# A change to a kernel

A Trainium2 kernel in raw Bass. Each change is traced through the code before it is run; then its result is given, and at the end why.

## The inputs

From the reference program:

~~~python
D_MODEL = 1024
BATCH = 1
SEQ = 512
DEPTH = 2
DEC_BATCH = 8
DEC_SEQ = 8
PAST_LEN = 1024
PAGE_SIZE = 128
N_A = DEPTH // 2
N_B = DEPTH - N_A
DN_HEADS = 6
DN_DK = 128
DN_DV = 128
DN_CONV = 4
DN_CHUNK = 64
DN_QKV = DN_HEADS * (2 * DN_DK + DN_DV)
DN_WIDTH = DN_HEADS * DN_DV
SB_HEADS = 12
SB_DH = 64
SB_WIDTH = SB_HEADS * SB_DH
SB_BIAS_INIT = -9.0
Q_BLOCK = 128
N_MEM = 256
MEM_HEADS = 4
MEM_DH = 64
MEM_WIDTH = MEM_HEADS * MEM_DH
D_FF = 2816
FFN_CONV = 3
EPS = 1e-6
A_DN_COLS = DN_QKV + DN_WIDTH + 2 * DN_HEADS
A_IN_COLS = A_DN_COLS + MEM_WIDTH
A_MIX = DN_WIDTH + MEM_WIDTH
B_IN_COLS = SB_WIDTH + MEM_WIDTH
B_MIX = SB_WIDTH + MEM_WIDTH
kernel_name = "yoco_deltanet_stickbreaking_decoder_step"
~~~

The reference program's inputs, by name, type and shape:

~~~text
x_prompt: float32 [1, 512, 1024]
x_sample: float32 [8, 8, 1024]
mem_prompt: float32 [1, 256, 1024]
cache_k: float32 [80, 128, 12, 64]
cache_v: float32 [80, 128, 12, 64]
page_table: int32 [8, 8]
cache_mem_k: float32 [2, 8, 256, 4, 64]
cache_mem_v: float32 [2, 8, 256, 4, 64]
state_dn: float32 [1, 8, 6, 128, 128]
state_dn_conv: float32 [1, 8, 3, 2304]
state_ffn_conv: float32 [2, 8, 2, 5632]
norm_mix_pre: float32 [2, 1024]
norm_mix_post: float32 [2, 1024]
norm_ffn_pre: float32 [2, 1024]
norm_ffn_post: float32 [2, 1024]
w_in_a: float32 [1, 1024, 3340]
w_out_a: float32 [1, 1024, 1024]
dn_conv_w: float32 [1, 4, 2304]
dn_a_log: float32 [1, 6]
dn_dt_bias: float32 [1, 6]
dn_o_gain: float32 [1, 128]
kv_norm: float32 [1024]
w_kv: float32 [1024, 1536]
w_in_b: float32 [1, 1024, 1024]
w_out_b: float32 [1, 1024, 1024]
sb_bias: float32 [1, 12]
mem_norm: float32 [2, 1024]
w_mem_kv: float32 [2, 1024, 512]
ffn_w_up: float32 [2, 1024, 5632]
ffn_conv_w: float32 [2, 3, 5632]
ffn_conv_b: float32 [2, 5632]
ffn_w_down: float32 [2, 2816, 1024]
~~~

## The kernel

This version passes the check below. Parts that the changes do not touch are left out, as marked.

~~~python
from contextlib import ExitStack
import numpy as np
import concourse.bass as bass
from concourse import mybir
from concourse.alu_op_type import AluOpType as ALU
ACT = mybir.ActivationFunctionType
F32 = mybir.dt.float32
F32R = mybir.dt.float32r
I32 = mybir.dt.int32
AX_X = mybir.AxisListType.X
P = 128
D_MODEL = 1024
KD = D_MODEL // P
SEQ = 512
DEC_B, DEC_T = 8, 8
NS = DEC_B * DEC_T
NT = SEQ + NS
# ... lines 18 to 20 left out
DN_TAPS, FF_TAPS = 4, 3
FF = 2816 // P
SB_H, DH = 12, 64
SBC = SB_H * DH // P
MEMC = 2
N_MEM = 256
# ... lines 27 to 36 left out
NCH = SEQ // P
# ... lines 38 to 41 left out
LEVELS_S = 3
class Steps:
    def __init__(self, sem, names):
        self.sem, self.names, self.n, self.next = sem, names, len(names), 0
    def mark(self, name):
        assert self.names[self.next % self.n] == name, (name, self.names[self.next % self.n])
        self.next += 1
        return 1
    def at(self, name, turn=0):
        return (turn + 1) * self.n + self.names.index(name) + 1
    def skip(self, eng, turn, *names):
        for name in names:
            self.mark(name)
        before = self.at(names[0], turn) - 1
        if before:
            eng.wait_ge(self.sem, before)
        eng.sem_inc(self.sem, len(names))
# ... lines 59 to 78 left out
UNIT_PLAN = [("mem0", 4), ("mem1", 4), ("in_a", QKV + DN_H + MEMC), ("out_a", KD), ("up0", 2 * FF), ("down0", 3 * KD),
             ("k", SBC), ("v", SBC), ("in_b", SBC + MEMC), ("out_b", KD), ("up1", 2 * FF), ("down1", 3 * KD)]
UNITS = dict(UNIT_PLAN)
# ... lines 82 to 86 left out
UNIT0, SPLIT0, X0 = {}, {}, {}
_u = _s = 0
for _name, _n in UNIT_PLAN:
    UNIT0[_name], SPLIT0[_name] = _u, _s
# ... lines 91 to 104 left out
def build(nc, d):
    with ExitStack() as ctx:
        def sb(name, *shape, dt=F32):
            return ctx.enter_context(nc.sbuf_tensor(name, list(shape), dt))
        def sem(name):
            return ctx.enter_context(nc.semaphore(name))
        PB = ctx.enter_context(nc.psum_tensor("PB", [P, 8, 512], F32))
        hT = sb("hT", P, KD, NT)
        at = nc.sbuf_base
        arena = sb("arena", P, ARENA)
        BIG, MIX, XN = (QKV + DN_H), (QKV + DN_H) + KD, (QKV + DN_H) + 2 * KD
        big = arena[:, 0:BIG * NT]
        allv = arena[:, 0:CH * NT].rearrange("p (c n) -> p c n", n=NT)
        mixT, xnT = allv[:, BIG:MIX, :], allv[:, MIX:XN, :]
# ... lines 119 to 123 left out
        mkv = sb("mkv", P, 2, 2, 2, N_MEM)
        mq = sb("mq", P, MEMC, NT)
        qmblk = sb("qmblk", P, MEMC, DEC_B, 4 * DEC_T)
# ... lines 127 to 139 left out
        tok = sb("tok", P, 9, NCH + 1, DN_H)
        small = sb("small", P, 48)
# ... lines 142 to 144 left out
        ones, ident = common[:, 0:P], common[:, P:2 * P]
# ... lines 146 to 155 left out
        PLACE = {"in_a": (Z, R, M), "out_a": (M, R, M), "k": (U, R, M), "in_b": (A, Z, A), "out_b": (M, R, M)}
        for layer in range(2):
            PLACE[f"up{layer}"] = (M, R, M)
            PLACE[f"down{layer}"] = (slice(0, FF), slice(FF, 2 * FF), slice(0, FF))
        AHEAD = 6
        hi_row = [0, 1, *range(18, FF), *range(2, 18)]
        parts = {(p.start, p.stop): nc.alloc_sbuf_tensor_at(f"parts{p.start}_{p.stop}", [P, p.stop - p.start, NT], F32R,
                                                            offset=at + 4 * NT * p.start)
                 for p in (A, R, M, Z, slice(0, FF), slice(FF, 2 * FF))}
        PLACE["v"] = PLACE["k"]
        PLACE = {n: (allv[:, x, :], parts[h.start, h.stop], parts[lo.start, lo.stop]) for n, (x, h, lo) in PLACE.items()}
# ... lines 167 to 173 stand in the diff
        o += 2 * (SEQ + 3)
        raws = kvr[:, o:o + 2 * DEC_B * 11].rearrange("p (a b n) -> p a b n", a=2, b=DEC_B)
        o += 2 * DEC_B * 11
        acc = kvr[:, o:o + 2 * NT].rearrange("p (a n) -> p a n", a=2)
        o += 2 * NT
        gate = kvr[:, o:o + NT]
        kvT = kvr[:, 0:SBC * NT].rearrange("p (c n) -> p c n", c=SBC)
        o = SBC * NT
        vtok = kvr[:, o:o + NCH * SBC * P].rearrange("p (t n) -> p t n", t=NCH)
        o += NCH * SBC * P
# ... lines 184 to 186 left out
        unit_done, evacuated = sem("unit_done"), sem("evacuated")
        mem_loaded, loaded, consts_b = sem("mem_loaded"), sem("loaded"), sem("consts_b")
        sq_ready, sq_summed, rstd_ready, normed = sem("sq_ready"), sem("sq_summed"), sem("rstd_ready"), sem("normed")
        post_sq, post_added, post_summed, scaled = sem("post_sq"), sem("post_added"), sem("post_summed"), sem("scaled")
        tapped = sem("tapped")
        dve_own, act_own, pool_own = sem("dve_own"), sem("act_own"), sem("pool_own")
# ... lines 193 to 200 left out
        mem_in = [sem("mem_in0"), sem("mem_in1")]
        hid = sem("hid")
        n_stored = [0]
        def store(eng, out, src):
            eng.dma_start(out, src).then_inc(stored, 16)
            n_stored[0] += 16
        class Own:
            def __init__(self, s):
                self.sem, self.value = s, 0
            def inc(self):
                self.value += 1
                return 1
        dv, ac, po = Own(dve_own), Own(act_own), Own(pool_own)
# ... lines 214 to 239 left out
        G = range(2)
# ... lines 241 to 244 left out
        def steps(prefix, table):
            return {e: Steps(sem(f"{prefix}_{e}"), names.split()) for e, names in table.items()}
# ... lines 247 to 283 left out
        dn_s = steps("dns", dn_table(LEVELS_S, True))
# ... lines 285 to 289 left out
        def pe_busy(bank_, n):
            for _ in range(n):
                nc.tensor.matmul(PB[:, bank_, 0:2 * P], ones, common[:, :], start=True, stop=True)
# ... lines 293 to 305 left out
        def act_exp(act, dst, n, last):
            last.then_inc(ac.sem, ac.inc())
            act.wait_ge(ac.sem, ac.value)
            nc.scalar.activation(dst[:, 0:n], dst[:, 0:n], ACT.Exp, scale=-0.5).then_inc(rstd_ready, 1)
        def act_stats(act, name, src, n=NT):
            for k in range(KD):
                if k >= 2:
                    act.wait_ge(sq_summed, squares[name] + k - 1)
                nc.scalar.activation(sq[:, k % 2, 0:n], src[:, k, 0:n], ACT.Square).then_inc(sq_ready, 1)
# ... lines 315 to 320 left out
        def dve_apply(dve, stat_name, name, src, dst, n=NT):
# ... lines 322 to 392 left out
        def dve_residual(dve, name, last_unit, then=None):
            src = downv if name.startswith("ffn") else outv
# ... lines 395 to 529 left out
        def act_evac(act, name, place, count, first=0, scale=1.0, func=ACT.Copy, split=True, split_end=True):
            u0 = UNIT0[name] + first
            def turn(i, ahead):
                for k in range(2):
                    act.wait_ge(unit_done, 2 * i + (u0 + k + 1))
                    for dst, src in place(i, k):
                        last = nc.scalar.activation(dst, src, func, scale=scale)
                    last.then_inc(evacuated, 1)
                    if ahead:
                        act_hi(act, name, i, k, first + 2)
# ... lines 540 to 626 left out
        def act_ffn(act, layer, ahead):
            name = f"up{layer}"
            u0, cb, wts = UNIT0[name], conv_base[name], ffw[:, layer, :, :]
            def turn(i):
                for k in range(2):
                    act_hi(act, name, i, k, 2)
                    act.wait_ge(evacuated, 2 * i + (u0 + k + 1))
                    act.wait_ge(pads_ready, 2 * i + (cb + k + 1))
                    act.wait_ge(y_ready, i + (cb // 2 + 1))
                    w = scalar_of(wts, 2 * i + k, 0)
                    nc.scalar.activation(acc[:, k, 0:SEQ], rawp[:, k, 0:SEQ], ACT.Copy, scale=w)
                    nc.scalar.activation(acc[:, k, SEQ:NT].rearrange("p (b t) -> p b t", b=DEC_B), raws[:, k, :, 0:DEC_T],
                                         ACT.Copy, scale=w).then_inc(tapped, 1)
                act.wait_ge(conv_done, 2 * i + (cb + 3))
                nc.scalar.activation(gate, acc[:, 0, :], ACT.Gelu_apprx_tanh,
                                     bias=scalar_of(wts, 2 * i, FF_TAPS)).then_inc(gated, 2)
# ... lines 643 to 646 left out
        def dve_ffn(dve, layer, ahead):
# ... lines 648 to 652 left out
            def turn(i):
                for k in range(2):
                    dve.wait_ge(unit_done, 2 * i + (u0 + k + 1))
                    dve.wait_ge(tail_kept, 2 * i + (cb + k + 1))
                    nc.vector.tensor_tensor(rawp[:, k, pad:pad + HALF], PB[:, k, 0:HALF], rstd_in[:, 0:HALF], ALU.mult)
                    nc.vector.tensor_tensor(rawp[:, k, pad + HALF:pad + SEQ], PB[:, 2 + k, 0:SEQ - HALF],
                                            rstd_in[:, HALF:SEQ], ALU.mult)
                    nc.vector.tensor_tensor(raws[:, k, :, pad:pad + DEC_T],
                                            PB[:, 2 + k, SEQ - HALF:HALF].rearrange("p (b t) -> p b t", b=DEC_B),
                                            rstd_in[:, SEQ:NT].rearrange("p (b t) -> p b t", b=DEC_B),
                                            ALU.mult).then_inc(evacuated, 1)
                    dve_lo(dve, name, i, k, 2)
                    dve.wait_ge(tapped, 2 * i + (tb + k + 1))
                    for tap in range(1, FF_TAPS):
                        w = scalar_of(wts, 2 * i + k, tap)
                        xp, xs = rawp[:, k, tap:tap + SEQ], raws[:, k, :, tap:tap + DEC_T]
                        ap_, as_ = acc[:, k, 0:SEQ], acc[:, k, SEQ:NT].rearrange("p (b t) -> p b t", b=DEC_B)
                        if tap > 1:
                            dve.wait_ge(dv.sem, 2 * i + (base + k + 1))
                        nc.vector.scalar_tensor_tensor(out=ap_, in0=xp, scalar=w, in1=ap_, op0=ALU.mult, op1=ALU.add)
                        last = nc.vector.scalar_tensor_tensor(out=as_, in0=xs, scalar=w, in1=as_, op0=ALU.mult, op1=ALU.add)
                        last.then_inc(dv.sem if tap == 1 else conv_done, 1)
                dve.wait_ge(gated, 2 * i + (cb + 3))
                dve.wait_ge(conv_done, 2 * i + (cb + 4))
                nc.vector.scalar_tensor_tensor(out=row(bigv, i), in0=acc[:, 1, :], scalar=scalar_of(wts, 2 * i + 1, FF_TAPS),
                                               in1=gate, op0=ALU.add, op1=ALU.mult).then_inc(y_ready, 1)
# ... lines 679 to 952 left out
        def dn_act(act, s, c, before, levels, T, sample, cols):
# ... lines 954 to 962 left out
            for g in G:
                wait("pe", f"ss{g}")
                nc.scalar.activation(heads(rq, g, P, T), bank(g, P, T), ACT.Ln, bias=epsc).then_inc(S_, mark(f"lq{g}"))
                nc.scalar.activation(heads(rk, g, P, T), bank(2 + g, P, T), ACT.Ln, bias=epsc).then_inc(S_, mark(f"lk{g}"))
            for g in G:
                wait("act", f"lk{g}")
                nc.scalar.activation(heads(rq, g, P, T), heads(rq, g, P, T), ACT.Exp, scale=-0.5).then_inc(S_, mark(f"rq{g}"))
                nc.scalar.activation(heads(rk, g, P, T), heads(rk, g, P, T), ACT.Exp, scale=-0.5).then_inc(S_, mark(f"rk{g}"))
            for g in G:
                wait("pe", f"gb{g}")
                nc.scalar.activation(heads(eg, g, P, T), bank(4 + g, P, T), ACT.Exp).then_inc(S_, mark(f"eg{g}"))
            for g in G:
                wait("dve", f"ga{g}2")
                nc.scalar.activation(heads(gamT, g, T, T), heads(gamT, g, T, T), ACT.Exp).then_inc(S_, mark(f"ga{g}"))
            for g in G:
                wait("pe", f"t0{g}")
                nc.scalar.activation(heads(Tm, g, T, T), bank(g, T, T), ACT.Copy).then_inc(S_, mark(f"t0{g}"))
            for l in range(1, levels):
                for g in G:
                    wait("pe", f"m{l}_{g}")
                    nc.scalar.activation(heads(M1, g, T, T), bank(g, T, T), ACT.Copy).then_inc(S_, mark(f"m{l}_{g}"))
            if not sample:
                for g in G:
                    wait("pe", f"wt{g}")
                    nc.scalar.activation(heads(WTn, g, P, T), bank(g, P, T), ACT.Copy, scale=-1.0).then_inc(S_, mark(f"wt{g}"))
                for g in G:
                    wait("pe", f"vn{g}")
                    nc.scalar.activation(heads(vnew, g, T, P), bank(2 + g, T, P), ACT.Copy).then_inc(S_, mark(f"vn{g}"))
            else:
                for h in range(DN_H):
                    wait("pe", "wt1" if h == 0 else f"vn{h - 1}")
                    nc.scalar.activation(WTd, bank(h // 3, P, T)[:, h % 3, :].rearrange("p (b t) -> p b t", b=DEC_B),
                                         ACT.Copy, scale=-1.0).then_inc(S_, mark(f"wt{h}"))
                    wait("pe", f"vn{h}")
                    nc.scalar.activation(vnew[0:T, h, :], PB[0:T, 2 + h % 2, 0:P], ACT.Copy).then_inc(S_, mark(f"vn{h}"))
# ... lines 998 to 1000 left out
            for g in G:
                wait("pe", f"os{g}")
                nc.scalar.activation(heads(ro, g, P, T), bank(g, P, T), ACT.Ln, bias=epsc, scale=1.0 / P).then_inc(S_, mark(f"ol{g}"))
            for g in G:
                wait("act", f"ol{g}")
                nc.scalar.activation(heads(ro, g, P, T), heads(ro, g, P, T), ACT.Exp, scale=-0.5).then_inc(S_, mark(f"or{g}"))
        def dn_dve(dve, s, c, before, levels, T, sample, cols, out):
# ... lines 1008 to 1063 left out
            else:
                for h in range(DN_H):
# ... lines 1066 to 1072 left out
                    nc.vector.tensor_tensor(S8[h % 2], S8[h % 2],
                                            eg[:, h, DEC_T - 1:T:DEC_T].unsqueeze(2).to_broadcast([P, DEC_B, P]),
# ... lines 1075 to 1086 left out
        def dn_pool(pool, s, c, before, levels, T, sample, vcols):
# ... lines 1088 to 1093 left out
            def six(m, i):
                return (m.unsqueeze(1).to_broadcast([T, DN_H, T]), tile_of(i, T, ct, 0, DN_H).unsqueeze(2).to_broadcast([T, DN_H, T]))
            a, b = six(cum, 1)
            nc.gpsimd.tensor_tensor(ug[0:T, :, 0:T], a, b, ALU.mult).then_inc(S_, mark("ug"))
            a, b = six(ident[0:T, 0:T], 0)
            nc.gpsimd.tensor_tensor(ib[0:T, :, 0:T], a, b, ALU.mult).then_inc(S_, mark("ib"))
            nc.gpsimd.tensor_copy(vst[:, :, 0:T], vcols).then_inc(S_, mark("vst"))
            for l in range(levels):
                if l == 0:
                    wait("dve", "lb1")
                elif l == 1:
# ... lines 1105 to 1107 left out
                nc.gpsimd.tensor_tensor(BT[0:T, :, 0:T], LT[0:T, :, 0:T],
                                        levelm[l][0:T, 0:T].unsqueeze(1).to_broadcast([T, DN_H, T]),
# ... lines 1110 to 1113 left out
        def dn_cols(c):
            def f(part, g):
                r = bigv[:, DN_H * part + 3 * g:DN_H * part + 3 * g + 3, :]
                return r[:, :, SEQ:NT] if isinstance(c, int) else r[:, :, bass.ds(c * P, P)]
            return f
        def dn_run(eng, e, fn, extra):
            eng.sem_inc(dn_p[e].sem, dn_p[e].n)
            eng.sem_inc(dn_s[e].sem, dn_s[e].n)
# ... lines 1122 to 1242 stand in the diff
                    src = PB[64 * e:64 * e + 64, 6, :].rearrange("p (g f b x) -> p g f b x", g=2, f=MEMC, b=4)
# ... lines 1244 to 1278 stand in the diff
                                          mixT[64 * e:64 * e + 64, 0:SBC, SEQ:NT].rearrange("p c (b t) -> p c b t", b=DEC_B))
            for h in range(4):
# ... lines 1281 to 1291 stand in the diff
        zP, sP = [xs_[:, 0:1280], xs_[:, 1280:2560]], xs_[:, 2560:3840]
        zb = [(0, 0), (1, 0), (2, 0), (1, 384)]
        ON_BANK = [(0,), (1, 3), (2,)]
        PAST = PAGES * P
        zS, sS = membuf[:, 0:ZW], membuf[:, ZW:2 * ZW]
        wT = membuf[:, 2 * ZW:2 * ZW + NC * P].rearrange("p (c r) -> p c r", c=NC)
        oS = membuf[:, 3328:3328 + 2 * P]
        qz = big[:, 12288:12288 + DEC_B * SBC * 32].rearrange("p (b f x) -> p b f x", b=DEC_B, f=SBC)
# ... lines 1300 to 1325 left out
        def pe_head_z(pe, h):
            s = hd["pe"]
            f, half = of_head(h)
            for bank_, js in enumerate(ON_BANK):
                if h:
                    pe.wait_ge(hd["dve"].sem, hd["dve"].at(f"d{bank_}", h - 1))
                for j in js:
                    last = nc.tensor.matmul(region(j), kvT[half, f, j * P:(j + 1) * P], mixT[half, f, j * P:SEQ],
# ... lines 1334 to 1355 left out
        def pe_set_z(pe, k):
            S = st["pe"]
# ... lines 1358 to 1380 left out
        def pe_set_r(pe, k):
            S = st["pe"]
            pe.wait_ge(st["act"].sem, st["act"].at("o1", k))
# ... lines 1384 to 1386 left out
        def pe_set_t(pe, k):
            S = st["pe"]
# ... lines 1389 to 1394 left out
            nc.tensor.transpose(PB[0:NS, 7, 0:P], zS[:, PAST:ZW], ident).then_inc(S.sem, S.mark("t2"))
        def pe_set_a(pe, k, bb):
            S = st["pe"]
# ... lines 1398 to 1445 left out
        def act_head_w(act, h):
            s = hd["act"]
            act.wait_ge(hd["dve"].sem, hd["dve"].at("d2", h))
            nc.scalar.activation(zP[h % 2], zP[h % 2], ACT.Exp).then_inc(s.sem, s.mark("w"))
        def act_head_s(act, h):
            s = hd["act"]
            act.wait_ge(hd["dve"].sem, hd["dve"].at("m", h - 1))
            nc.scalar.activation(sP, sP, ACT.Exp).then_inc(s.sem, s.mark("a"))
            act.wait_ge(s.sem, s.at("a", h - 1))
            nc.scalar.activation(sP, sP, ACT.Ln, bias=onec).then_inc(s.sem, s.mark("l"))
        def act_head_o(act, h):
# ... lines 1457 to 1459 left out
            nc.scalar.activation(mixT[half, f, 0:SEQ], PB[half, 3, :], ACT.Copy).then_inc(s.sem, s.mark("o"))
        def act_set_t(act, k):
            S = st["act"]
            act.wait_ge(st["pe"].sem, st["pe"].at("t0", k))
            nc.scalar.activation(wT[:, 0:4, :], PB[:, 4, :].rearrange("p (c r) -> p c r", c=4),
                                 ACT.Copy).then_inc(S.sem, S.mark("t0"))
            act.wait_ge(st["pe"].sem, st["pe"].at("t2", k))
            nc.scalar.activation(wT[0:NS, PAGES, :], PB[0:NS, 7, 0:P], ACT.Copy).then_inc(S.sem, S.mark("t2"))
        def act_set_m(act, k):
            S = st["act"]
            act.wait_ge(st["pe"].sem, st["pe"].at("r", k + 1))
            pair, f0 = block_of(k, 0)
            for e in range(2):
                half = slice(64 * e, 64 * e + 64)
                for bb in range(2):
                    x = 16 * bb + 8 * e
                    src = PB[half, 6, (2 + bb) * P:(3 + bb) * P]
                    if k % 3 == 1:
                        dst = mixT[half, f0:f0 + 2, SEQ:NT].rearrange("p f (r b t) -> p r b f t", b=2, t=DEC_T)[
                            :, pair:pair + 2, bb, :, :]
                        src = src.rearrange("p (r f x) -> p r f x", r=2, x=32)[:, :, :, x:x + DEC_T]
                    else:
                        dst = mixT[half, 0:4, SEQ + (2 * pair + bb) * DEC_T:SEQ + (2 * pair + bb + 1) * DEC_T]
                        src = src.rearrange("p (f x) -> p f x", x=32)[:, :, x:x + DEC_T]
                    last = nc.scalar.activation(dst, src, ACT.Copy)
            last.then_inc(S.sem, S.mark("m"))
        def act_set_y(act, k):
            S = st["act"]
            bias = sbias[:, k % 3 % 2:k % 3 % 2 + 1]
            for span in range(2):
                act.wait_ge(page_used, gran_no["k", k, 1, span] + 1)
                nc.scalar.activation(zS[:, 512 * span:512 * span + 512], PB[:, 4 + span, :], ACT.Identity,
                                     bias=bias).then_inc(S.sem, S.mark(f"y{span}"))
            act.wait_ge(st["pe"].sem, st["pe"].at("zn", k - 1))
            nc.scalar.activation(zS[:, PAST:ZW], PB[:, 7, 0:NS], ACT.Identity, bias=bias).then_inc(S.sem, S.mark("yn"))
        def act_set_s(act, k):
            S = st["act"]
# ... lines 1497 to 1500 left out
        def act_set_w(act, k):
            S = st["act"]
            act.wait_ge(st["dve"].sem, st["dve"].at("d", k - 1))
            nc.scalar.activation(zS, zS, ACT.Exp).then_inc(S.sem, S.mark("xw"))
        def act_set_o(act, k, bb):
            S = st["act"]
# ... lines 1507 to 1559 left out
        def dve_head_z(dve, h):
# ... lines 1561 to 1569 left out
            dve.wait_ge(s.sem, s.at("e2", h - 1))
# ... lines 1571 to 1575 left out
        def dve_set_t(dve, k):
            S = st["dve"]
            dve.wait_ge(st["pe"].sem, st["pe"].at("t1", k))
            nc.vector.tensor_copy(wT[:, 4:8, :], PB[:, 5, :].rearrange("p (c r) -> p c r", c=4)).then_inc(S.sem, S.mark("t1"))
        def dve_set_k(dve, k):
            S = st["dve"]
# ... lines 1582 to 1586 left out
        def dve_set_s(dve, k):
            S = st["dve"]
            dve.wait_ge(st["act"].sem, st["act"].at("xl", k - 1))
            nc.vector.tensor_tensor(sS, sS, zS, ALU.max).then_inc(S.sem, S.mark("s"))
        def dve_set_c(dve, k):
            S = st["dve"]
# ... lines 1593 to 1595 left out
        def dve_set_d(dve, k):
            S = st["dve"]
            dve.wait_ge(S.sem, S.at("c", k - 1))
            nc.vector.tensor_tensor(zS, zS, sS, ALU.subtract).then_inc(S.sem, S.mark("d"))
        def dve_sb(dve):
            nc.vector.tensor_tensor(pick, pick, biash[:, :].unsqueeze(1).to_broadcast([P, 2, SB_H]),
                                    ALU.mult).then_inc(dv.sem, dv.inc())
            dve.wait_ge(dv.sem, dv.value)
            nc.vector.tensor_reduce(sbias[:, :], pick, AX_X, ALU.add).then_inc(bias_ready, 1)
# ... lines 1605 to 1629 left out
        def pool_queries(pool):
            nc.gpsimd.memset(qz[:, :, :, :], 0.0).then_inc(po.sem, po.inc())
            pool.wait_ge(po.sem, po.value)
            by_pair = qz[:, :, :, :].rearrange("p (r b) f x -> p r b f x", b=2)
            for e in range(2):
                half = slice(64 * e, 64 * e + 64)
                for bb in range(2):
                    src = mixT[half, 0:SBC, SEQ:NT].rearrange("p f (r b t) -> p r b f t", b=2, t=DEC_T)
# ... lines 1638 to 1649 left out
        def act_kv(act):
            for u in range(SBC):
                act_hi(act, "k", 0, u % 2, u // 2 * 2 + 2)
                if u == 1:
                    act.wait_ge(xhi, X0["in_b"])
# ... lines 1655 to 1681 left out
        def _(pe):
# ... lines 1683 to 1699 left out
            for layer in range(2):
                if layer:
# ... lines 1702 to 1704 left out
                    pe_split(pe, "in_b")
# ... lines 1706 to 1715 left out
        def _(act):
            act.sem_inc(gated, 2)
# ... lines 1718 to 1720 left out
            act_stats(act, "mem", mixT, N_MEM)
# ... lines 1722 to 1734 left out
            act_evac(act, "in_a", chunked(mq), 2, first=QKV + DN_H, scale=DH ** -0.5, split=False, split_end=False)
            nc.scalar.preload_act_table_set(EXP_LN)
            act_sums(act)
            act.wait_ge(conv_done, 2 + QKV)
            act.wait_ge(tail_kept, 2 + QKV)
            dn_run(act, "act", dn_act, lambda c: (dn_cols(c),))
# ... lines 1741 to 1747 stand in the diff
            for layer in range(2):
                if layer:
                    act_pre(act, "k", "ffn_post0")
                    act_kv(act)
                    act_mem(act, 1)
                    act_sb(act)
# ... lines 1754 to 1763 left out
                def gated_chunk(c):
                    y0 = 1 + conv_base[f"up{layer}"] // 2
                    act.wait_ge(y_ready, y0 + (c + 1 if c < 18 else FF))
                    if c == AHEAD:
                        act.wait_ge(unit_done, UNIT0[f"down{layer}"])
# ... lines 1769 to 1775 left out
        def _(dve):
            dve.sem_inc(conv_done, 2)
            dve.sem_inc(y_ready, 1)
            mn = [bigv[:, 0:KD, :], bigv[:, KD:2 * KD, :]]
            dve.wait_ge(mem_loaded, MEM_LOADS)
            for layer in range(2):
                dve_apply(dve, "mem", f"mem{layer}", mixT, mn[layer], N_MEM)
# ... lines 1783 to 1789 left out
            dve.wait_ge(evacuated, UNIT0["in_a"] + UNITS["in_a"])
            dve.wait_ge(gated, 2 + QKV)
            dn_run(dve, "dve", dn_dve, lambda c: (dn_cols(c), (lambda g: mixT[:, 3 * g:3 * g + 3, SEQ:NT]) if isinstance(c, int)
                                                 else (lambda g: mixT[:, 3 * g:3 * g + 3, bass.ds(c * P, P)])))
# ... lines 1794 to 1813 left out
        def _(pool):
# ... lines 1815 to 1819 left out
            pool.sem_inc(tail_kept, 2)
# ... lines 1821 to 1832 left out
            pool.wait_ge(unit_done, UNIT0["out_a"])
# ... lines 1834 to 1836 left out
            nc.gpsimd.memset(WTm[:, :, :], 0.0).then_inc(po.sem, po.inc())
            pool.wait_ge(po.sem, po.value)
            dn_run(pool, "pool", dn_pool, lambda c: ((bigv[:, 2 * DN_H:3 * DN_H, SEQ:NT] if isinstance(c, int)
                                                      else bigv[:, 2 * DN_H:3 * DN_H, bass.ds(c * P, P)]),))
            pool.wait_ge(dn_s["dve"].sem, dn_s["dve"].at("oz1"))
            pool_mem(pool, 0)
            for layer in range(2):
                if layer:
                    pool.dma_start(pconst[:, 0:CSB], d["c_sb"]).then_inc(consts_b, 16)
                    pool.wait_ge(evacuated, UNIT0["in_b"] + UNITS["in_b"])
# ... lines 1847 to 1863 left out
        def _(sp):
            def load(s, dst, src):
                sp.dma_start(dst, src).then_inc(s, 16)
# ... lines 1867 to 1872 left out
            def feed(name, first=0, count=None):
                n = UNITS[name] if count is None else count
                def pair(i, first):
                    u0, s0 = UNIT0[name] + first, SPLIT0[name] + first
                    own = first > 0 or not isinstance(i, int)
                    for k in range(2):
                        if (name if own else AFTER.get(name)) in PLAIN:
                            sp.wait_ge(unit_done, 2 * i + (u0 + k - 1))
                        elif u0:
                            sp.wait_ge(lo_ready, 2 * i + (s0 + k - 1))
                        r = 2 * i + (u0 + k)
                        src = d["w8"][r] if isinstance(r, int) else d["w8"][bass.ds(r, 1), :, :].rearrange("a p n -> p (a n)")
                        sp.dma_start(ring[:, k, :], src).then_inc(w_full[k], 16)
# ... lines 1886 to 1906 left out
            sp.wait_ge(evacuated, UNIT0["in_a"])
            store(sp, d["o_mkv"], mkv[:, :, :, :, :].rearrange("p l w c n -> p (l w c n)"))
            feed("out_a", count=2)
            sp.wait_ge(unit_done, UNIT0["out_a"])
            for h in range(2):
                sp.dma_start(S8[h], d["state_dn"][h]).then_inc(s8_in[h], 16)
            sp.wait_ge(dn_p["dve"].sem, dn_p["dve"].at("s5", NCH - 1))
            store(sp, d["o_dns_p"], Sst[:, :, :])
            for h in range(DN_H):
                sp.wait_ge(dn_s["dve"].sem, dn_s["dve"].at(f"sn{h}"))
                sp.dma_start(d["o_dns_s"][h], S8[h % 2]).then_inc(s8_out, 16)
                if h + 2 < DN_H:
                    sp.wait_ge(s8_out, 16 * (h + 1))
                    sp.dma_start(S8[h % 2], d["state_dn"][h + 2]).then_inc(s8_in[h % 2], 16)
            sp.wait_ge(s8_out, 16 * DN_H)
            def mem_load(layer, g):
                km, vm = memkv[g]
                sp.dma_start(km[:, :, :, :].rearrange("p b c m -> p b (c m)"),
                             d["cache_mk"][layer, 4 * g:4 * g + 4].rearrange("b p n -> p b n")).then_inc(mem_in[g], 16)
                sp.dma_start(vm[:, :, :, :].rearrange("p b c m -> p b (c m)"),
                             d["cache_mv"][layer, 4 * g:4 * g + 4].rearrange("b p n -> p b n")).then_inc(mem_in[g], 16)
            mem_load(0, 0)
            sp.wait_ge(dn_s["dve"].sem, dn_s["dve"].at("oz1"))
# ... lines 1930 to 1936 left out
            def page_number(at):
                return sp.value_load(pages[0:1, at:at + 1])
# ... lines 1939 to 1942 left out
            def page_loads(n):
# ... lines 1944 to 1948 left out
                if n >= SLOTS:
                    sp.wait_ge(page_used, n - SLOTS + 1)
                for x in range(gran_pages[n]):
                    at = (2 * (pair + x // 4) + bb) * PAGES + 4 * span + x % 4
                    page = page_at[at] if at in page_at else page_number(at)
                    sp.dma_start(to[:, x, :], cache[bass.ds(page, 1), :, f0 * P:f0 * P + wide].rearrange(
                        "a p n -> p (a n)")).then_inc(page_in[n % SLOTS], 16)
            feed("in_b")
            sp.wait_ge(evacuated, UNIT0["in_b"])
            sp.wait_ge(v_read, SBC)
            sp.dma_start(d["o_k"], kvT[:, :, :]).then_inc(kv_stored, 16)
            sp.dma_start(d["o_v"], vtok[:, :, :]).then_inc(kv_stored, 16)
            sp.dma_start(d["o_vs"], vnew64[0:NS, :]).then_inc(kv_stored, 16)
            sp.wait_ge(unit_done, UNIT0["out_b"])
            mem_load(1, 0)
            mem_load(1, 1)
            feed("out_b", count=2)
# ... lines 1966 to 1972 stand in the diff
                    keep_pages(block_of(k, 0)[0])
                page_loads(n)
            feed("out_b", first=2, count=KD - 2)
            feed("up1")
            feed("down1")
            for k in range(0, KD, 2):
                sp.wait_ge(hid, HID["ffn_post1"] - KD + k + 2)
                store(sp, d["o_y"][k:k + 2].rearrange("c p n -> p c n"), hT[:, k:k + 2, :])
            sp.wait_ge(kv_stored, 16 * 3)
            sp.wait_ge(stored, n_stored[0])
def kernel(**inputs):
# ... lines 1984 to 2005 left out
    parts = {"mem0": x["w_mem_kv"][0], "mem1": x["w_mem_kv"][1],
             "in_a": np.concatenate([wa[:, :zcols], wa[:, zcols + 2 * DN_H:]], 1), "out_a": x["w_out_a"][0],
             "up0": halves(x["ffn_w_up"][0]), "v": x["w_kv"][:, SBC * P:], "k": x["w_kv"][:, :SBC * P], "in_b": wb, "out_b": x["w_out_b"][0],
# ... lines 2009 to 2014 left out
    arrays = {
        "xT": A(np.concatenate([x["x_prompt"].reshape(SEQ, -1), x["x_sample"].reshape(NS, -1)]).T.reshape(nu, P, NT)),
        "memT": A(x["mem_prompt"][0].T.reshape(nu, P, N_MEM)),
# ... lines 2018 to 2056 left out
    mv = mkv[:, :, 1].transpose(1, 2, 0, 3).reshape(2, 1, N_MEM, 4, DH)
# ... lines 2058 to 2062 left out
~~~

## The check

Each version is built for the chip and then run in the instruction-level simulator with its race detector on. The run must end, and the outputs must be finite and agree with the reference within bounds. A version can fail by a data race, a semaphore race, a deadlock, NaN or inf, wrong values, a read of memory that it has not written, or a refusal by the build. The simulator fills memory that was never written with NaN and refuses most reads of bytes that still belong to an earlier tile. The race detector takes semaphore waits and drains, with what follows from them, as order. Queue order serves between TensorE's matmuls and transposes, except in the row-tile case below; on another engine it does not order a compute instruction's write after an earlier compute instruction's read, whatever the distance. It also counts as data races, when nothing orders them, two engines on one PSUM bank and 32-partition quadrant, reads included; two matmuls from different row tiles of one tiling mode into one bank and quadrant; and two Pool instructions in which different Q7 cores both read or both write the same 16 partitions, the cores being counted from each operand's start partition. A wait on an engine's compute instruction covers its earlier compute instructions. Most reads of SBUF or PSUM bytes last written under another tensor's name are refused, padding included.

## Change 1, to the kernel above

~~~diff
--- before.py
+++ after.py
@@ -167,7 +167,7 @@
         outv = allv[:, A, :]
         downv = allv[:, 2 * FF:2 * FF + KD, :]
         epsc, alog, dtb, ogain = small[:, 0:1], small[:, 1:7], small[:, 7:13], small[:, 13:14]
-        nalog, vmax, vsum, vrec = small[:, 14:20], small[:, 20:24], small[:, 24:28], small[:, 28:32]
+        nalog = small[:, 14:20]
         onec = small[:, 32:33]
         o = KVR - (2 * (SEQ + 3) + 2 * DEC_B * 11 + 3 * NT)
         rawp = kvr[:, o:o + 2 * (SEQ + 3)].rearrange("p (a n) -> p a n", a=2)
@@ -1122,121 +1122,127 @@
             with eng.Fori(0, NCH) as c:
                 fn(eng, dn_p, c, (dn_p, c - 1), LEVELS, P, False, *extra(c))
             fn(eng, dn_s, NCH, (dn_p, NCH - 1), LEVELS_S, NS, True, *extra(NCH))
-        ma = {}
-        for layer in range(2):
-            ma[layer] = (steps(f"map{layer}", dict(
-                pe="tr sc av", act="tc e0 e1 e2 e3 o", dve="mx rc pn", pool="st")),
-                steps(f"mas{layer}", dict(pe="sc tr av tv", act="e0 e1 tc oc o0 o1", dve="mx rc pn", pool="qz")))
         xs_ = xflat
-        prob = xs_[:, 0:1024].rearrange("p (h m) -> p h m", h=4)
-        probT = xs_[:, 1024:2048].rearrange("p (x t) -> p x t", x=8)
-        mqst = xs_[:, 2048:2048 + MEMC * P].rearrange("p (c t) -> p c t", c=MEMC)
+        prob = [xs_[:, i * 1024:(i + 1) * 1024].rearrange("p (h m) -> p h m", h=4) for i in range(2)]
+        probT = [xs_[:, i * 1024:(i + 1) * 1024].rearrange("p (x t) -> p x t", x=8) for i in range(2, 4)]
+        vmax, vsum, vrec = ([small[:, o_:o_ + 4], small[:, o_ + 13:o_ + 17]] for o_ in (20, 24, 28))
+        m_asked, m_scored, m_maxed, m_exped, m_scaled = (sem(f"m_{n}") for n in ("asked", "scored", "maxed", "exped", "scaled"))
+        m_turned, m_copied, m_mixed, m_out = (sem(f"m_{n}") for n in ("turned", "copied", "mixed", "out"))
+        m_moved, m_back = sem("m_moved"), sem("m_back")
+        def nth(layer, t):
+            return (NCH + 1) * layer + t + 1
         memkv = [(a[:, 0:2048].rearrange("p (b c m) -> p b c m", b=4, c=MEMC),
                   a[:, 2048:4096].rearrange("p (b c f) -> p b c f", b=4, c=2)) for a in (membuf, big[:, 7168:11264])]
         def pe_mem(pe, layer):
-            sp_, ss_ = ma[layer]
             mk, mv = mkv[:, layer, 0, :, :], mkv[:, layer, 1, :, :]
-            s, S = sp_, sp_["pe"]
             def scores(t):
-                pe.wait_ge(s["pool"].sem, s["pool"].at("st", t))
+                if t >= 2:
+                    pe.wait_ge(m_exped, nth(layer, t - 2))
                 for x in range(4):
                     e, f = x // 2, x % 2
-                    last = nc.tensor.matmul(PB[:, e, f * N_MEM:(f + 1) * N_MEM], mqst[64 * e:64 * e + 64, f, :],
+                    last = nc.tensor.matmul(PB[:, 2 * (t % 2) + e, f * N_MEM:(f + 1) * N_MEM],
+                                            mq[64 * e:64 * e + 64, f, t * P:(t + 1) * P],
                                             mk[64 * e:64 * e + 64, f, :], start=True, stop=True)
-                last.then_inc(S.sem, S.mark("sc"))
-            def turn(t, end):
-                pe.wait_ge(s["dve"].sem, s["dve"].at("pn", t))
-                for x in range(8):
-                    last = nc.tensor.transpose(PB[:, 2 + x // 4, (x % 4) * P:(x % 4 + 1) * P],
-                                               prob[:, x // 2, (x % 2) * P:(x % 2 + 1) * P], ident)
-                last.then_inc(S.sem, S.mark("tr"))
-                if end:
-                    S.skip(pe, t, "sc")
-                else:
-                    scores(t + 1)
-                pe.wait_ge(s["act"].sem, s["act"].at("tc", t))
+                last.then_inc(m_scored, 1)
+            def sample_scores():
+                pe.wait_ge(m_asked, layer + 1)
+                pe.wait_ge(m_exped, nth(layer, NCH - 2))
+                for g in G:
+                    pe.wait_ge(mem_in[g], 32 * (layer + 1))
+                    for b in range(4):
+                        for f in range(MEMC):
+                            last = nc.tensor.matmul(PB[32 * b:32 * b + 32, g, 0:N_MEM], qmblk[:, f, 4 * g + b, :],
+                                                    memkv[g][0][:, b, f, :], start=f == 0, stop=f == MEMC - 1)
+                last.then_inc(m_scored, 1)
+            def turn(t):
+                pe.wait_ge(m_scaled, nth(layer, t))
+                if t:
+                    pe.wait_ge(m_copied, nth(layer, t - 1))
+                for x in range(8 if t < NCH else 4):
+                    last = nc.tensor.transpose(PB[:, 4 + x // 4, (x % 4) * P:(x % 4 + 1) * P],
+                                               prob[t % 2][:, x // 2, (x % 2) * P:(x % 2 + 1) * P], ident)
+                last.then_inc(m_turned, 1)
+            def mixed(t):
+                pe.wait_ge(m_copied, nth(layer, t))
+                if t >= 2:
+                    pe.wait_ge(m_out, nth(layer, t - 2))
                 for x in range(4):
                     e, f = x // 2, x % 2
                     h = 2 * f + e
                     for mc in range(2):
-                        last = nc.tensor.matmul(PB[64 * e:64 * e + 64, 6, f * P:(f + 1) * P],
-                                                mv[:, mc, h * DH:(h + 1) * DH], probT[:, 2 * x + mc, :],
+                        last = nc.tensor.matmul(PB[64 * e:64 * e + 64, 6 + t % 2, f * P:(f + 1) * P],
+                                                mv[:, mc, h * DH:(h + 1) * DH], probT[t % 2][:, 2 * x + mc, :],
                                                 start=mc == 0, stop=mc == 1)
-                last.then_inc(S.sem, S.mark("av"))
-                if not end:
-                    pe_busy(7, 8)
-            S.skip(pe, -1, "tr")
+                last.then_inc(m_mixed, 1)
+            def sample_mixed():
+                pe.wait_ge(m_copied, nth(layer, NCH))
+                for g in G:
+                    for mc in range(2):
+                        for b in range(4):
+                            last = nc.tensor.matmul(PB[32 * b:32 * b + 32, 2 + g, 0:MEMC * P],
+                                                    probT[0][:, 2 * g + mc, 32 * b:32 * b + 32], memkv[g][1][:, b, mc, :],
+                                                    start=mc == 0, stop=mc == 1)
+                last.then_inc(m_mixed, 1)
+                pe.wait_ge(m_moved, layer + 1)
+                for x in range(4):
+                    last = nc.tensor.transpose(PB[:, 6, x * P:(x + 1) * P], prob[0][:, 2 + x // 2, x % 2 * P:(x % 2 + 1) * P],
+                                               ident)
+                last.then_inc(m_back, 1)
+            if layer:
+                pe.wait_ge(evacuated, UNIT0["in_b"] + UNITS["in_b"])
+            else:
+                pe.wait_ge(dn_s["dve"].sem, dn_s["dve"].at("oz1"))
             scores(0)
-            S.skip(pe, -1, "av")
-            with pe.Fori(0, NCH - 1) as t:
-                turn(t, False)
-            turn(NCH - 1, True)
-            s = ss_
-            pe.sem_inc(s["pe"].sem, s["pe"].n)
-            pe.wait_ge(s["pool"].sem, s["pool"].at("qz"))
-            pe.wait_ge(sp_["act"].sem, sp_["act"].at("o", NCH - 1))
-            for g in G:
-                pe.wait_ge(mem_in[g], 32 * (layer + 1))
-                for b in range(4):
-                    for f in range(MEMC):
-                        last = nc.tensor.matmul(PB[32 * b:32 * b + 32, g, 0:N_MEM], qmblk[:, f, 4 * g + b, :],
-                                                memkv[g][0][:, b, f, :], start=f == 0, stop=f == MEMC - 1)
-            last.then_inc(s["pe"].sem, s["pe"].mark("sc"))
-            pe.wait_ge(s["dve"].sem, s["dve"].at("pn"))
-            for x in range(4):
-                last = nc.tensor.transpose(PB[:, 2, x * P:(x + 1) * P], prob[:, x // 2, x % 2 * P:(x % 2 + 1) * P], ident)
-            last.then_inc(s["pe"].sem, s["pe"].mark("tr"))
-            pe.wait_ge(s["act"].sem, s["act"].at("tc"))
-            for g in G:
-                for mc in range(2):
-                    for b in range(4):
-                        last = nc.tensor.matmul(PB[32 * b:32 * b + 32, 4 + g, 0:MEMC * P],
-                                                probT[:, 2 * g + mc, 32 * b:32 * b + 32], memkv[g][1][:, b, mc, :],
-                                                start=mc == 0, stop=mc == 1)
-            last.then_inc(s["pe"].sem, s["pe"].mark("av"))
-            pe.wait_ge(s["act"].sem, s["act"].at("oc"))
-            for x in range(4):
-                last = nc.tensor.transpose(PB[:, 6, x * P:(x + 1) * P], prob[:, 2 + x // 2, x % 2 * P:(x % 2 + 1) * P], ident)
-            last.then_inc(s["pe"].sem, s["pe"].mark("tv"))
+            scores(1)
+            for t in range(NCH):
+                if t + 2 < NCH:
+                    scores(t + 2)
+                elif t + 2 == NCH:
+                    sample_scores()
+                turn(t)
+                if t:
+                    mixed(t - 1)
+            turn(NCH)
+            mixed(NCH - 1)
+            sample_mixed()
         def act_mem(act, layer):
-            s, ss_ = ma[layer]
-            S = s["act"]
-            def turn(t, now, after):
-                if now:
-                    act.wait_ge(s["pe"].sem, s["pe"].at("tr", t))
-                    nc.scalar.activation(probT[:, :, :], PB[:, 2:4, :].rearrange("p a (x t) -> p (a x) t", t=P),
-                                         ACT.Copy).then_inc(S.sem, S.mark("tc"))
+            def exped(t):
+                act.wait_ge(m_maxed, nth(layer, t))
+                if t >= 2:
+                    act.wait_ge(m_turned, nth(layer, t - 2))
+                for h in range(4 if t < NCH else 2):
+                    src = (PB[:, 2 * (t % 2) + h // 2, (h % 2) * N_MEM:(h % 2 + 1) * N_MEM] if t < NCH
+                           else PB[:, h, 0:N_MEM])
+                    last = nc.scalar.activation(prob[t % 2][:, h, :], src, ACT.Exp, bias=vmax[t % 2][:, h:h + 1],
+                                                accum_out=vsum[t % 2][:, h:h + 1])
+                last.then_inc(m_exped, 1)
+            def copied(t):
+                act.wait_ge(m_turned, nth(layer, t))
+                if t >= 2:
+                    act.wait_ge(m_mixed, nth(layer, t - 2))
+                if t < NCH:
+                    nc.scalar.activation(probT[t % 2][:, :, :], PB[:, 4:6, :].rearrange("p a (x t) -> p (a x) t", t=P),
+                                         ACT.Copy).then_inc(m_copied, 1)
                 else:
-                    S.skip(act, t, "tc")
-                if after:
-                    act.wait_ge(s["dve"].sem, s["dve"].at("mx", t + 1))
-                    for h in range(4):
-                        nc.scalar.activation(prob[:, h, :], PB[:, h // 2, (h % 2) * N_MEM:(h % 2 + 1) * N_MEM], ACT.Exp,
-                                             bias=vmax[:, h:h + 1], accum_out=vsum[:, h:h + 1]).then_inc(S.sem, S.mark(f"e{h}"))
-                else:
-                    S.skip(act, t, "e0", "e1", "e2", "e3")
-                if now:
-                    act.wait_ge(s["pe"].sem, s["pe"].at("av", t))
-                    nc.scalar.activation(mixT[:, 6:8, bass.ds(t * P, P)], PB[:, 6, 0:2 * P].rearrange("p (f t) -> p f t", f=2),
-                                         ACT.Copy).then_inc(S.sem, S.mark("o"))
-                else:
-                    S.skip(act, t, "o")
-            turn(-1, False, True)
-            with act.Fori(0, NCH - 1) as t:
-                turn(t, True, True)
-            turn(NCH - 1, True, False)
-            s = ss_
-            act.sem_inc(s["act"].sem, s["act"].n)
-            act.wait_ge(s["dve"].sem, s["dve"].at("mx"))
-            for g in G:
-                nc.scalar.activation(prob[:, g, :], PB[:, g, 0:N_MEM], ACT.Exp, bias=vmax[:, g:g + 1],
-                                     accum_out=vsum[:, g:g + 1]).then_inc(s["act"].sem, s["act"].mark(f"e{g}"))
-            act.wait_ge(s["pe"].sem, s["pe"].at("tr"))
-            nc.scalar.activation(probT[:, 0:4, :], PB[:, 2, :].rearrange("p (x t) -> p x t", x=4),
-                                 ACT.Copy).then_inc(s["act"].sem, s["act"].mark("tc"))
-            act.wait_ge(s["pe"].sem, s["pe"].at("av"))
-            nc.scalar.activation(prob[:, 2:4, :], PB[:, 4:6, 0:N_MEM], ACT.Copy).then_inc(s["act"].sem, s["act"].mark("oc"))
-            act.wait_ge(s["pe"].sem, s["pe"].at("tv"))
+                    nc.scalar.activation(probT[0][:, 0:4, :], PB[:, 4, :].rearrange("p (x t) -> p x t", x=4),
+                                         ACT.Copy).then_inc(m_copied, 1)
+            def put(t):
+                act.wait_ge(m_mixed, nth(layer, t))
+                nc.scalar.activation(mixT[:, 6:8, t * P:(t + 1) * P],
+                                     PB[:, 6 + t % 2, 0:2 * P].rearrange("p (f t) -> p f t", f=2), ACT.Copy).then_inc(m_out, 1)
+            exped(0)
+            exped(1)
+            for t in range(NCH):
+                copied(t)
+                if t:
+                    put(t - 1)
+                if t + 2 <= NCH:
+                    exped(t + 2)
+            copied(NCH)
+            put(NCH - 1)
+            act.wait_ge(m_mixed, nth(layer, NCH))
+            nc.scalar.activation(prob[0][:, 2:4, :], PB[:, 2:4, 0:N_MEM], ACT.Copy).then_inc(m_moved, 1)
+            act.wait_ge(m_back, layer + 1)
             for e in range(2):
                 for f in range(MEMC):
                     h = 2 * f + e
@@ -1244,35 +1250,32 @@
                     last = nc.scalar.activation(
                         mixT[64 * e:64 * e + 64, 6 + f, SEQ:NT].rearrange("p (g b t) -> p g b t", g=2, b=4),
                         src[:, :, f, :, 8 * h:8 * h + 8], ACT.Copy)
-                last.then_inc(s["act"].sem, s["act"].mark(f"o{e}"))
+            last.then_inc(m_out, 1)
         def dve_mem(dve, layer):
-            s, ss_ = ma[layer]
-            dve.sem_inc(s["dve"].sem, s["dve"].n)
-            with dve.Fori(0, NCH) as t:
-                dve.wait_ge(s["pe"].sem, s["pe"].at("sc", t - 1))
-                nc.vector.tensor_reduce(vmax, PB[:, 0:2, :].rearrange("p a (e m) -> p (a e) m", e=2), AX_X, ALU.max,
-                                        negate=True).then_inc(s["dve"].sem, s["dve"].mark("mx"))
-                dve.wait_ge(s["act"].sem, s["act"].at("e3", t - 1))
-                nc.vector.reciprocal(vrec, vsum).then_inc(s["dve"].sem, s["dve"].mark("rc"))
-                dve.wait_ge(s["dve"].sem, s["dve"].at("rc", t))
-                nc.vector.tensor_tensor(prob, prob, vrec.unsqueeze(2).to_broadcast([P, 4, N_MEM]),
-                                        ALU.mult).then_inc(s["dve"].sem, s["dve"].mark("pn"))
-            s = ss_
-            dve.sem_inc(s["dve"].sem, s["dve"].n)
-            dve.wait_ge(s["pe"].sem, s["pe"].at("sc"))
-            nc.vector.tensor_reduce(vmax[:, 0:2], PB[:, 0:2, 0:N_MEM], AX_X, ALU.max, negate=True).then_inc(
-                s["dve"].sem, s["dve"].mark("mx"))
-            dve.wait_ge(s["act"].sem, s["act"].at("e1"))
-            nc.vector.reciprocal(vrec[:, 0:2], vsum[:, 0:2]).then_inc(s["dve"].sem, s["dve"].mark("rc"))
-            dve.wait_ge(s["dve"].sem, s["dve"].at("rc"))
-            nc.vector.tensor_tensor(prob[:, 0:2, :], prob[:, 0:2, :], vrec[:, 0:2].unsqueeze(2).to_broadcast([P, 2, N_MEM]),
-                                    ALU.mult).then_inc(s["dve"].sem, s["dve"].mark("pn"))
+            def maxed(t):
+                dve.wait_ge(m_scored, nth(layer, t))
+                if t >= 2:
+                    dve.wait_ge(m_exped, nth(layer, t - 2))
+                if t < NCH:
+                    nc.vector.tensor_reduce(vmax[t % 2], PB[:, 2 * (t % 2):2 * (t % 2) + 2, :].rearrange("p a (e m) -> p (a e) m", e=2),
+                                            AX_X, ALU.max, negate=True).then_inc(m_maxed, 1)
+                else:
+                    nc.vector.tensor_reduce(vmax[0][:, 0:2], PB[:, 0:2, 0:N_MEM], AX_X, ALU.max, negate=True).then_inc(m_maxed, 1)
+            def scaled(t):
+                n = 4 if t < NCH else 2
+                dve.wait_ge(m_exped, nth(layer, t))
+                nc.vector.reciprocal(vrec[t % 2][:, 0:n], vsum[t % 2][:, 0:n]).then_inc(dv.sem, dv.inc())
+                dve.wait_ge(dv.sem, dv.value)
+                nc.vector.tensor_tensor(prob[t % 2][:, 0:n, :], prob[t % 2][:, 0:n, :],
+                                        vrec[t % 2][:, 0:n].unsqueeze(2).to_broadcast([P, n, N_MEM]),
+                                        ALU.mult).then_inc(m_scaled, 1)
+            maxed(0)
+            maxed(1)
+            for t in range(NCH + 1):
+                scaled(t)
+                if t + 2 <= NCH:
+                    maxed(t + 2)
         def pool_mem(pool, layer):
-            s, ss_ = ma[layer]
-            pool.sem_inc(s["pool"].sem, s["pool"].n)
-            pool.sem_inc(ss_["pool"].sem, ss_["pool"].n)
-            nc.gpsimd.tensor_copy(mqst, mq[:, :, 0:P]).then_inc(s["pool"].sem, s["pool"].mark("st"))
-            pool.wait_ge(s["pool"].sem, s["pool"].at("st", 0))
             if layer:
                 for e in range(2):
                     nc.gpsimd.tensor_copy(qblk[64 * e:64 * e + 64, :, :, 8 * e:8 * e + 8],
@@ -1281,11 +1284,8 @@
                 e = h % 2
                 last = nc.gpsimd.tensor_copy(qmblk[64 * e:64 * e + 64, h // 2, :, 8 * h:8 * h + 8],
                                              mq[64 * e:64 * e + 64, h // 2, SEQ:NT].rearrange("p (b t) -> p b t", b=DEC_B))
-            last.then_inc(ss_["pool"].sem, ss_["pool"].mark("qz"))
-            pool.wait_ge(ss_["pool"].sem, ss_["pool"].at("qz"))
-            with pool.Fori(1, NCH) as t:
-                pool.wait_ge(s["pe"].sem, s["pe"].at("sc", t - 2))
-                nc.gpsimd.tensor_copy(mqst, mq[:, :, bass.ds(t * P, P)]).then_inc(s["pool"].sem, s["pool"].mark("st"))
+            last.then_inc(m_asked, 1)
+            pool.wait_ge(m_asked, layer + 1)
         hd = steps("hd", dict(pe="c0 c1 c2 z0 z1 z2 v", act="w a l o", dve="d0 d1 d2 e0 e1 e2 m x"))
         st = steps("st", dict(pe="r t0 t1 t2 zn a0 a1", act="t0 t2 m y0 y1 yn xe xl o0 xw o1", dve="t1 k n s c d"))
         zoff = [0, 512, 896, 1152]
@@ -1741,7 +1741,7 @@
             act_mem(act, 0)
             act_hi(act, "out_a", 0, 0)
             act.wait_ge(dn_s["dve"].sem, dn_s["dve"].at("oz1"))
-            act.wait_ge(ma[0][1]["act"].sem, ma[0][1]["act"].at("o1"))
+            act.wait_ge(m_out, nth(0, NCH))
             act_xhi(act, "out_a", lambda c: None)
             act_hi(act, "out_a", 0, 1)
             act_out(act, "out_a", "mix_post0")
@@ -1966,7 +1966,7 @@
             keep_pages(0)
             for n in range(3):
                 page_loads(n)
-            sp.wait_ge(ma[1][1]["pe"].sem, ma[1][1]["pe"].at("av"))
+            sp.wait_ge(m_mixed, nth(1, NCH))
             for n in range(3, len(grans)):
                 kind, k, bb, span = grans[n]
                 if kind == "k" and k > 1 and k != 4 and (bb, span) == (0, 0):
~~~

### Trace

1. Hunks in order.
- Hunk 1: the names `vmax`, `vsum`, `vrec` leave the `small` line.
- Hunk 2: the `map`/`mas` step tables and `mqst` go. `prob` becomes two buffers at `xs_` 0:1024 and 1024:2048, `probT` two at 2048:3072 and 3072:4096. The stats get second copies in `small`. Eleven `m_*` semaphores and `nth` = 5·layer+t+1 are added. `pe_mem` and `act_mem` are unrolled: scores in banks 0-1/2-3, transposes in 4-5, mixes in 6/7, sample mix in 2-3.
- Hunk 3: `dve_mem` is unrolled into `maxed`/`scaled`; Pool's first `mqst` copy goes.
- Hunk 4: Pool signals `m_asked`; its staging loop goes.
- Hunks 5 and 6: two waits move to `m_out` at 5 and `m_mixed` at 10.

2. Do the new slices overlap? vmax is 20:24 and 33:37, vsum 24:28 and 37:41, vrec 28:32 and 41:45. `onec` is 32:33 and `small` has 48 columns, so nothing printed collides. Other users of `small` 33:45 would be in left-out lines. `xs_` use grows from 2304 to 4096 columns; printed code already reaches 3840 (`sP`). The extent of `xflat` and its aliases at 2304:4096 are left out. Four step tables give way to eleven semaphores, so the count does not grow.

3. Counts per layer. `m_scored`: scores 0-3 plus sample = 5. `m_maxed`, `m_exped`, `m_scaled`, `m_turned`, `m_copied`: t = 0..4, 5 each. `m_mixed`: four mixes plus `sample_mixed` = 5. `m_out`: four puts plus the final copies = 5. Each has one incrementing engine. `nth(0,4)`=5 and `nth(1,4)`=10 are the last increments, matching the old `o1` and `av`.

4. Program orders.
- PE: sc0 sc1 sc2 tr0 sc3 tr1 mix0 ss tr2 mix1 tr3 mix2 tr4 mix3 smix back.
- ACT: e0 e1 c0 e2 c1 p0 e3 c2 p1 e4 c3 p2 c4 p3 moved out.
- DVE: mx0 mx1 s0 mx2 s1 mx3 s2 mx4 s3 s4.

Is there a cycle? sc2 needs e0; tr0 needs s0, which needs e0. c0 needs tr0. e2 needs mx2 (sc2, e0) and tr0. sc3 needs e1; tr1 needs s1 and c0. mix0 needs c0; c1 needs tr1; p0 needs mix0. e3 needs mx3 and tr1. ss needs e2, `m_asked` and `mem_in`, the latter two as before. tr2 needs s2 and c1. c2 needs tr2 and mix0. mix1 follows tr2 and feeds p1. e4 needs mx4 (ss, e2) and tr2. tr3 needs s3 and c2; mix2 needs c2 and p0. c3 needs tr3 and mix1; p2 needs mix2. tr4 needs s4 and c3; mix3 needs c3 and p1; c4 needs tr4 and mix2. Every wait points backwards, so these lines do not deadlock.

5. Banks 0-3. `scores(t)` waits `m_exped` at t-2; that exp waited on `m_maxed` t-2, so both readers of the pair are done. ss writes banks 0-1 after e2. DVE's max and ACT's exp on one bank are separated by `m_maxed`; mx(t+1) runs beside e(t) on the other pair. smix writes banks 2-3, last read by e3 and mx3; `m_copied` at c4 is later on ACT than e3 and covers it. Row tiles e=0 and e=1 go to different banks, `2 * (t % 2) + e`. ss (K=128) follows row-tile-1 writes of sc2 to bank 1 only after e2, which followed sc2's completion.

6. Banks 4-5. `turn(t)` waits `m_copied` t-1, the only reader. tr4 writes bank 4 after c3. Bank 7 was written before only by `pe_busy`; `mixed(1)` now writes it after c1, far down the chain from the entry wait.

7. Banks 6-7. mix2 waits `m_out` for p0, mix3 for p1. The back transposes write bank 6, last read by p2; `m_moved` is later on ACT than p2. p3 reads bank 7 only after `m_mixed` for mix3, while smix writes 2-3: different banks. The accumulation order inside `mixed` closes each group (mc 0, 1) before the next `start` in the same bank and quadrants. The Trainium skill, PSUM — Partial Sum Buffer, says that a first matmul clears bits and not data, so finished f=0 columns survive. In smix the interleaved groups b sit in different quadrants.

8. `prob`. e(t) waits `m_turned` t-2; tr(t-2) waited `m_scaled` t-2, so both the PE read and the DVE rewrite are done. The `m_moved` copy writes `prob[0][:, 2:4]`, read by tr2, and waits `m_mixed` for smix, later on PE. tr4 reads `prob[0][:, x // 2]` for x<4, heads 0-1, written by e4 and scaled by s4. `probT[t % 2]`: c(t) waits `m_mixed` t-2; c4 overwrites `probT[0][:, 0:4]` after mix2.

9. Stats. mx(t) writes vmax after `m_exped` t-2. e(t) writes vsum, read by the reciprocal of s(t-2); the wait on tr(t-2) carries `m_scaled` t-2, which is later on DVE. Does the reciprocal of s(t) overwrite vrec while the multiply of s(t-2) reads it, on the same engine? s(t) waits `m_exped` t, e(t) waited `m_turned` t-2, and tr(t-2) waited `m_scaled` t-2, so the chain orders it. For s4 this is e4, tr2, s2. The read of vrec waits on `dv.sem`. The `dv` counter gains ten increments through `dv.inc()`; loop code such as `base + k + 1` takes its base in left-out lines.

10. Removed Pool block. Its `st` step carried Pool's waits to PE: `oz1` in layer 0 and `evacuated` of `in_b` in layer 1. PE now waits on both itself, `pe.wait_ge(dn_s["dve"].sem, dn_s["dve"].at("oz1"))` and the `evacuated` line. Who wrote `mq`? ACT in `act_evac(act, "in_a", chunked(mq), ...)`; DVE waits `evacuated` for all of `in_a` before `dn_run`, so `oz1` carries it. The operand is fp32 SBUF at partition 0 or 64, matching `mk`, under its own name. Pool still waits on its own `m_asked`, so later Pool writes follow its copies.

11. Layer crossing. In layer 1, t=0 and 1 have no reuse waits. The entry wait on `evacuated` follows the whole of layer 0's projections, which follow `m_out` 5 on ACT. e0 and mx0 hang from sc0. After the block, ACT's final copies wait `m_back`; some following users of banks 2-3 and 7 are in left-out lines, and all ACT reads precede the last `m_out` increment.

12. Index check. Score column x = 2e+f lands at bank e, half f; exp reads h//2, h%2; transposes give `probT` index 2x+mc; `mixed` uses head 2f+e. This matches the old mapping. The `mq` slice `t * P:(t + 1) * P` equals what was staged.

13. Weighing. No printed access is unordered and the counts agree. The open points are the size and aliases of `xflat` beyond 2304, `small` 33:45, and the `dv` bases, all left out. The riskiest new access is the reciprocal rewriting `vrec[t % 2]`, closed through `act.wait_ge(m_turned, nth(layer, t - 2))`. The forecast is a pass.

Verdict before the run: it passes the check (chance of passing: 77 in 100).

### Result

The version passed the check. It also gave the right result on a Trainium2 chip.

## Why change 1 passed

A near version failed with a data race:

~~~text
RaceCondition: Serialization hazard (Pool instruction with Q7 core 0 writing SBUF partitions 64-79 then Pool instruction with Q7 core 4 writing SBUF partitions 64-79): the earlier instruction is Pool instruction #296 and engine Pool is only synchronized with Pool instructions through #287 when the current instruction issues; two Q7 cores both reading, or both writing, the same 16 SBUF partitions at the same time can corrupt data and hang the Pool engine (seen on trn2 hardware). Make the Pool engine wait for the earlier instruction's completion before it issues the current one.
Earlier instruction:
[cut]
~~~

From that version to this one:

~~~diff
--- before.py
+++ after.py
@@ -1286,4 +1286,5 @@
                                              mq[64 * e:64 * e + 64, h // 2, SEQ:NT].rearrange("p (b t) -> p b t", b=DEC_B))
             last.then_inc(m_asked, 1)
+            pool.wait_ge(m_asked, layer + 1)
         hd = steps("hd", dict(pe="c0 c1 c2 z0 z1 z2 v", act="w a l o", dve="d0 d1 d2 e0 e1 e2 m x"))
         st = steps("st", dict(pe="r t0 t1 t2 zn a0 a1", act="t0 t2 m y0 y1 yn xe xl o0 xw o1", dve="t1 k n s c d"))
~~~

The easiest place to break was the end of `pool_mem`. For odd `h` the copy into `qmblk[64 * e:64 * e + 64, ...]` starts at partition 64. The check counts cores from the operand's start partition, so core 0 writes partitions 64-79 there, while an instruction starting at partition 0 writes them with core 4. The rule comes from the message and the check: two Q7 cores must not both read, or both write, the same 16 partitions in two Pool instructions without a wait or an explicit drain between them, whatever the tensor.

`pool.wait_ge(m_asked, layer + 1)` supplies that wait; it covers all earlier copies. In the kernel before the change, Pool's wait on `"qz"` did this. Without the line, the near version issued a core-4 write while Pool was synchronized only through #287, with #296 open. The printed message names neither instruction: #296 is likely one of these upper-half copies, the later one likely a write starting at partition 0 such as the `qz` memset.

The near version on the chip: not run.

The trace in hindsight. The forecast was right. Step 10 held the deciding line, "Pool still waits on its own `m_asked`", but never stated the Q7 core rule, and step 13 ranked `vrec` riskiest instead. Step 10 also omitted the removed Pool self-wait on `"st"`.

Step 6, "written before only by `pe_busy`", is false outside `pe_mem`: `pe_set_t` also transposes into bank 7. Step 11, "t=0 and 1 have no reuse waits", is false: `turn(1)` waits `m_copied` at 6 before rewriting banks 4-5.

Steps 2, 9 and 11 rested on left-out lines. The simulator pass and the correct chip result settle those doubts for these inputs: `xflat` up to 4096, `small` 33:45, the `dv` bases.

To carry over. When a rewrite replaces a Pool block's semaphores, check that a wait or an explicit drain, or what follows from them, still orders Pool between an instruction that reads or writes from partition 64 and a later one that does the same to those partitions from partition 0, even on a different tensor.
